# A change to a kernel

A Trainium2 kernel in raw Bass. Each change is traced through the code before it is run; then its result is given, and at the end why.

## The inputs

From the reference program:

~~~python
D_MODEL = 1024
BATCH = 1
SEQ = 256
DEPTH = 2
N_MIXERS = 2
N_A = (DEPTH + N_MIXERS - 1) // N_MIXERS
N_B = DEPTH // N_MIXERS
RWKV_HEAD = 64
RWKV_HEADS = D_MODEL // RWKV_HEAD
D_DECAY_LORA = max(32, int(round(1.8 * D_MODEL ** 0.5 / 32)) * 32)
D_AAA_LORA = max(32, int(round(1.8 * D_MODEL ** 0.5 / 32)) * 32)
D_MV_LORA = max(32, int(round(1.3 * D_MODEL ** 0.5 / 32)) * 32)
D_GATE_LORA = max(32, int(round(0.6 * D_MODEL ** 0.8 / 32)) * 32)
GN_EPS = RWKV_HEAD * 1e-5
ATT_HEADS = 16
ATT_HEAD_DIM = D_MODEL // ATT_HEADS
KV_LATENT = 128
IDX_HEADS = 8
IDX_DIM = 64
TOPK_MAX = 256
TOPK_DIV = 4
Q_BLOCK = 128
DSA_PROJ = ATT_HEADS * ATT_HEAD_DIM + KV_LATENT + IDX_HEADS * IDX_DIM + IDX_DIM + IDX_HEADS
REL_BUCKETS = 32
REL_MAX_DIST = 128
FFN_HIDDEN = -(-8 * D_MODEL // (3 * 256)) * 256
DEEPNORM_ALPHA = (2 * DEPTH) ** 0.25
DEEPNORM_BETA = (8 * DEPTH) ** -0.25
LN_EPS = 1e-5
DEPTH_2 = 4
N_MIXERS_2 = 3
N_FOX_LAYERS = (DEPTH_2 + 2) // 3
def setup_inputs(seed=0):
    out = dict(first_inputs(seed))
    for name, value in second_inputs(seed + 1).items():
        if name != "x":
            out[name + "_2"] = value
    return out
def setup_inputs(seed=0):
    import zlib
    import numpy as np
    out = dict(_drawn_inputs(seed))
    spreads = {}
    factors = {'rwkv_w1': 5.678,
     'rwkv_w2': 6.048,
     'rwkv_a1': 2.706,
     'rwkv_a2': 2.688,
     'rwkv_k_k': 5.525,
     'rwkv_k_a': 3.451,
     'rwkv_lnx_g': 4.338,
     'rwkv_lnx_b': 4.184,
     'dsa_kv_norm': 6.44,
     'fox_q_gain_2': 8.0,
     'fox_k_gain_2': 8.0,
     'gla_o_gain_2': 4.555,
     'gdn_o_gain_2': 5.702}
    for name, (base, spread) in spreads.items():
        noise = np.random.default_rng([zlib.crc32(name.encode()), seed]).standard_normal(out[name].shape)
        drawn = base * np.exp(spread * noise) if base else spread * noise
        out[name] = jnp.asarray(drawn.astype(out[name].dtype))
    for name, factor in factors.items():
        out[name] = (out[name] * factor).astype(out[name].dtype)
    return out
~~~

## The kernel

This version passes the check below. Parts that the changes do not touch are left out, as marked.

~~~python
from contextlib import ExitStack, contextmanager
import numpy as np
import concourse.bass as bass
from concourse import mybir
F32 = mybir.dt.float32
F32R = mybir.dt.float32r
U32 = mybir.dt.uint32
ALU = mybir.AluOpType
ACT = mybir.ActivationFunctionType
AX_X = mybir.AxisListType.X
P = 128
T = 256
NT = T // P
D = 1024
KD = D // P
COLS = 512
KG = 4
NRAW = 3
NSPL = 3
# ... lines 20 to 24 left out
def constants():
# ... lines 26 to 39 left out
    for i in range(NT):
        parts.append((f"causal{i}", np.where(key <= P * i + s, 0.0, NEG)))
    parts.append(("strict", np.where(t < s, 0.0, NEG)))
    parts.append(("incl_t", np.where(s <= t, 0.0, NEG)))
    parts.append(("gram_mask", np.concatenate([s < t, s <= t, s < t, s <= t], 1)))
    for n in range(7):
        low = ((s >> (n + 1)) == (t >> (n + 1))) & ((s >> n) & 1 == 1) & ((t >> n) & 1 == 0)
        parts.append((f"low{n}", low))
    for n in range(7):
        low = ((s >> (n + 1)) == (t >> (n + 1))) & ((s >> n) & 1 == 1) & ((t >> n) & 1 == 0)
        parts.append((f"up{n}", low.T))
    parts.append(("half0", s < mid))
    parts.append(("half1", s >= mid))
    parts.append(("mhalf", np.full((P, 32), -0.5)))
# ... lines 54 to 57 left out
    parts.append(("buckets", np.arange(P)[:, None] == bucket[None, :]))
    where, at = {}, 0
# ... lines 60 to 63 left out
class Core:
    def __init__(self, nc, a, ctx):
        self.nc, self.a, self.ctx = nc, a, ctx
        self.names = 0
        _, self.where = constants()
        ncon = sum(w for _, w in self.where.values())
        base = 16640
        end = 229344
        self.at = base
        self.x = self.fixed("x_res", [P, NT, D])
        self.con = self.fixed("con", [P, ncon])
        self.cols = self.fixed("cols", [P, 384])
        self.gates = self.fixed("gates", [P, D])
        self.condz = self.fixed("condz", [P, KD, 32])
        self.modc = self.fixed("modc", [P, 2, 6 * KD])
        self.raw = self.fixed("w_raw", [P, NRAW, KG, COLS])
        self.s0 = self.at
        top = end // 32 * 32
        size = NSPL * KG * COLS * 4
        self.lo_at, self.hi_at = top - size, top - 2 * size
        self.htl_at = self.hi_at - 8192
# ... lines 85 to 89 left out
        self.hi_done = ctx.enter_context(nc.semaphore("w_hi_done"))
        self.lo_done = ctx.enter_context(nc.semaphore("w_lo_done"))
        self.used = ctx.enter_context(nc.semaphore("w_split_used"))
        self.direct = ctx.enter_context(nc.semaphore("w_raw_used"))
        self.loaded = ctx.enter_context(nc.semaphore("x_and_consts_loaded"))
        self.stored = ctx.enter_context(nc.semaphore("out_stored"))
# ... lines 96 to 101 stand in the diff
        t = self.nc.alloc_sbuf_tensor_at(name, shape, dt, offset=self.at)
        self.at += -(-n // 32) * 32
        return t
    def place(self, name, shape, offset, dt=F32):
        n = int(np.prod(shape[1:])) * 4
        assert offset + n <= 229344, (name, offset, n)
        self.names += 1
        return self.nc.alloc_sbuf_tensor_at(f"{name}_{self.names}", shape, dt, offset=offset)
    def split_rings(self):
        return (self.place("w_hi", [P, NSPL, KG, COLS], self.hi_at, F32R),
                self.place("w_lo", [P, NSPL, KG, COLS], self.lo_at, F32R))
    def act_pair(self, at_hi=None, n=KD):
        hi = self.hth_at if at_hi is None else at_hi
        return (self.place("act_hi", [P, n, T], hi, F32R),
                self.place("act_lo", [P, n, T], hi + n * T * 4, F32R))
    def c(self, name, rows=P):
        at, w = self.where[name]
        return self.con[0:rows, at:at + w]
    def plan(self, name, w, blocks, direct=False):
        ktot = w.shape[0] // P
        job = []
        for cols in blocks:
# ... lines 124 to 126 left out
            for k0 in range(0, ktot, KG):
                nk = min(KG, ktot - k0)
                g = len(self.chunks)
                kind = sum(c["direct"] == direct for c in self.chunks)
                self.chunks.append(dict(g=g, slot=g % NRAW, direct=direct, idx=kind, k0=k0, nk=nk,
                                        width=width, w=w, cols=cols))
                blk.append(self.chunks[-1])
            job.append(blk)
        self.jobs.setdefault(name, []).extend(job)
    def landed(self, c):
        return 16 * sum(len(d["cols"]) for d in self.chunks[:c["g"] + 1] if d["slot"] == c["slot"])
    def issue(self, sp, upto):
        upto = min(upto, len(self.chunks))
        while self.issued < upto:
            c = self.chunks[self.issued]
            if c["g"] >= NRAW:
                old = self.chunks[c["g"] - NRAW]
                sp.wait_ge(self.direct if old["direct"] else self.lo_done, old["idx"] + 1)
                if not old["direct"]:
                    sp.wait_ge(self.hi_done, old["idx"] + 1)
            at = 0
            for c0, n in c["cols"]:
                src = c["w"][c["k0"] * P:(c["k0"] + c["nk"]) * P, c0:c0 + n].rearrange("(k p) n -> p k n", p=P)
# ... lines 150 to 156 stand in the diff
            act.wait_ge(self.used, c["idx"] - NSPL + 1)
# ... lines 158 to 163 stand in the diff
            dve.wait_ge(self.used, c["idx"] - NSPL + 1)
        self.nc.vector.tensor_tensor(lo[:, s, 0:c["nk"], 0:c["width"]], self.raw[:, c["slot"], 0:c["nk"], 0:c["width"]],
                                     hi[:, s, 0:c["nk"], 0:c["width"]].bitcast(F32), ALU.subtract).then_inc(self.lo_done, 1)
    def mm_block(self, pe, blk, hi, lo, xh, xl, out, ready=None):
        nc = self.nc
        for c in blk:
# ... lines 170 to 172 left out
            s, w = c["idx"] % NSPL, c["width"]
            for t in range(NT):
                for j in range(c["nk"]):
# ... lines 176 to 179 left out
                    nc.tensor.matmul(out(t)[:, 0:w], xh[:, k, tok], hi[:, s, j, 0:w], start=first, stop=False)
                    nc.tensor.matmul(out(t)[:, 0:w], xh[:, k, tok], lo[:, s, j, 0:w], start=False, stop=False)
                    r = nc.tensor.matmul(out(t)[:, 0:w], xl[:, k, tok], hi[:, s, j, 0:w], start=False, stop=last)
# ... lines 183 to 211 left out
SH1, SC1, GT1, SH2, SC2, GT2 = range(6)
def stage_init(core, early):
# ... lines 214 to 216 left out
    with core.stage("init") as (block, sem):
# ... lines 218 to 235 left out
        def _(pe):
            pe.wait_ge(sem("ident"), 16)
            pe.wait_ge(sem("rows"), 16 * 7)
            for i, n in enumerate((88, P, 96)):
# ... lines 240 to 242 left out
        def _(act):
            act.wait_ge(sem("turned"), 1)
            for i, n in enumerate((88, P, 96)):
# ... lines 246 to 255 left out
class Ada:
    def __init__(self, core, at, items, banks):
        self.core, self.items, self.banks = core, items, banks
        self.part = [core.place("ada_part", [P, COLS], at + 2048 * i) for i in range(2)]
    def pe_sums(self, pe, sem, n):
        core, ps = self.core, self.core.ps
# ... lines 262 to 264 left out
        for c in core.jobs[f"ada{l}"][b]:
            pe.wait_ge(core.wsem[c["slot"]], core.landed(c))
            for j in range(c["nk"]):
                k = c["k0"] + j
                r = core.nc.tensor.matmul(ps[32 * j:32 * j + 32, self.banks[0], :], core.condz[:, k, :],
                                          core.raw[:, c["slot"], j, :], start=(k < KG), stop=(k >= KG))
            r.then_inc(core.direct, 1)
    def pe_turn(self, pe, sem, n):
        core, ps = self.core, self.core.ps
# ... lines 274 to 280 left out
    def act_part(self, act, sem, n):
        core = self.core
        l, b = self.items[n]
        act.wait_ge(core.direct, core.jobs[f"ada{l}"][b][-1]["idx"] + 1)
# ... lines 285 to 287 left out
    def dve_cols(self, dve, sem, n):
        core = self.core
# ... lines 290 to 293 left out
        core.nc.vector.scalar_tensor_tensor(core.modc[:, l, nb * b:nb * b + nb], core.ps[:, self.banks[1], 0:nb], one,
                                            core.cols[:, ADA_B + 48 * l + nb * b:ADA_B + 48 * l + nb * b + nb],
                                            ALU.add, ALU.add).then_inc(sem("ada_cols"), 1)
# ... lines 297 to 338 left out
class Source:
    def __init__(self, core, kind, at, src=None, scale=None, ln=None, mod=None):
        self.core, self.kind, self.src, self.scale, self.ln, self.mod = core, kind, src, scale, ln, mod
        self.hi, self.lo = core.act_pair()
# ... lines 343 to 357 left out
    def pool(self, pool, sem):
        nc, core = self.core.nc, self.core
# ... lines 360 to 363 left out
        if self.kind == "ln":
# ... lines 365 to 368 left out
            for t in range(NT):
                pool.wait_ge(sem("xg"), t + 1)
                nc.gpsimd.tensor_tensor(core.x[:, t, :], core.x[:, t, :], self.gb[:, 1, :], ALU.add).then_inc(sem("xgb"), 1)
    def dve_norm(self, dve, sem):
        nc, core = self.core.nc, self.core
        if self.kind == "ln":
# ... lines 375 to 380 left out
            for t in range(NT):
                dve.wait_ge(sem("mv"), t + 1)
                nc.vector.tensor_scalar(self.ve[:, t:t + 1], self.mv[:, t, 1:2], LN_EPS, None, ALU.add).then_inc(sem("ve"), 1)
# ... lines 384 to 389 left out
            nc.vector.tensor_tensor(self.bs, self.sc, column(core, ml, sh), ALU.add).then_inc(sem("gs"), 1)
# ... lines 391 to 393 left out
        elif self.kind == "rms":
            for t in range(NT):
                dve.wait_ge(sem("ss"), t + 1)
                nc.vector.tensor_scalar(self.ve[:, t:t + 1], self.ss[:, t:t + 1], 1.0 / D, RMS_EPS, ALU.mult, ALU.add).then_inc(sem("ve"), 1)
    def act_squares(self, act, sem):
        nc, core = self.core.nc, self.core
# ... lines 400 to 404 left out
        nc, core = self.core.nc, self.core
# ... lines 406 to 411 left out
    def pe(self, pe, sem):
        nc, core, ps = self.core.nc, self.core, self.core.ps
        frm = {"plain": self.src, "rms": core.x, "ln": self.xn if self.kind == "ln" else None}[self.kind]
# ... lines 415 to 422 left out
    def act_hi(self, act, sem, b):
# ... lines 424 to 426 left out
        if self.kind == "plain":
            nc.scalar.copy(self.hi[:, 2 * b:2 * b + 2, :], frm).then_inc(sem("xhi"), 2)
            return
        for j in range(2):
            k = 2 * b + j
            if self.kind == "ln":
                r = nc.scalar.activation(self.hi[:, k, :], frm[:, j, :], ACT.Identity, scale=self.gs[:, k:k + 1], bias=self.bs[:, k:k + 1])
            else:
                r = nc.scalar.activation(self.hi[:, k, :], frm[:, j, :], ACT.Copy, scale=self.scale[:, k:k + 1])
            r.then_inc(sem("xhi"), 1)
    def dve_lo(self, dve, sem, b):
# ... lines 438 to 441 left out
        if self.kind == "plain":
            nc.vector.tensor_tensor(self.lo[:, two, :], frm, self.hi[:, two, :].bitcast(F32), ALU.subtract).then_inc(sem("xlo"), 2)
        elif self.kind == "rms":
            for j in range(2):
                k = 2 * b + j
                nc.vector.scalar_tensor_tensor(self.lo[:, k, :], frm[:, j, :], self.scale[:, k:k + 1], self.hi[:, k, :].bitcast(F32),
                                               ALU.mult, ALU.subtract).then_inc(sem("xlo"), 1)
        else:
            for j in range(2):
                k = 2 * b + j
                nc.vector.tensor_scalar(self.full[:, k, :], frm[:, j, :], self.gs[:, k:k + 1], self.bs[:, k:k + 1],
                                        ALU.mult, ALU.add).then_inc(sem("xfull"), 1)
            dve.wait_ge(sem("xfull"), 2 * b + 2)
            nc.vector.tensor_tensor(self.lo[:, two, :], self.full[:, two, :], self.hi[:, two, :].bitcast(F32), ALU.subtract).then_inc(sem("xlo"), 2)
# ... lines 456 to 466 left out
    def dve_lead(self, dve, sem, split):
# ... lines 468 to 471 left out
            self.dve_lo(dve, sem, b)
            if b == 1:
                split(1)
# ... lines 475 to 481 stand in the diff
    made = isinstance(src, Source)
    xh, xl = (src.hi, src.lo) if made else src
    chunks = [c for blk in job for c in blk]
    hi, lo = core.split_rings()
    ends = {blk[-1]["idx"]: n for n, blk in enumerate(job)}
    with core.stage(name) as (block, sem):
        def steady(eng, who, split, lead):
            due, done = [], 0
            if lead is not None:
                lead(lambda m: split(chunks[m]))
                done = 3
            def take(n):
                if on == who:
                    eng.wait_ge(core.used, job[n][-1]["idx"] + 1)
# ... lines 496 to 502 stand in the diff
                    split(c)
                if c["idx"] in ends:
                    due.append(ends[c["idx"]])
# ... lines 506 to 508 left out
        def _(sp):
            if made:
                src.sync(sp, sem)
            if ("sync", 0) in side:
                side["sync", 0](sp, sem)
            core.issue(sp, chunks[-1]["g"] + 1 + NRAW)
        @block.tensor
        def _(pe):
            if made:
                src.pe(pe, sem)
            for n, blk in enumerate(job):
                if n >= 2:
                    pe.wait_ge(sem("taken"), per_block * (n - 1))
                core.mm_block(pe, blk, hi, lo, xh, xl, lambda t: core.ps[:, 2 * (n % 2) + t, :],
                              src.ready(pe, sem) if made and n == 0 else None)
                if ("pe", n) in side:
                    side["pe", n](pe, sem)
        @block.scalar
        def _(act):
            steady(act, "act", lambda c: core.split_hi(act, hi, c),
                   (lambda split: src.act_lead(act, sem, split)) if made else None)
        @block.vector
        def _(dve):
            steady(dve, "dve", lambda c: core.split_lo(dve, hi, lo, c),
                   (lambda split: src.dve_lead(dve, sem, split)) if made else None)
        if made or ("pool", 0) in side:
            @block.gpsimd
            def _(pool):
                if made:
                    src.pool(pool, sem)
                if ("pool", 0) in side:
                    side["pool", 0](pool, sem)
def copy_out(core, dst, src):
    def evac(act, n, out, sem):
        if src.kind == "rms":
            act.wait_ge(sem("rstd"), 1)
        for t in range(NT):
            scale = src.rs[:, t:t + 1] if src.kind == "rms" else 1.0
            core.nc.scalar.activation(dst(n, t), out(t), ACT.Copy, scale=scale).then_inc(sem("taken"), 1)
    return evac
def residual_out(core, gated, at):
    nc = core.nc
    tmp = core.place("gy", [P, D // COLS, NT, COLS], at) if gated else None
    def evac(dve, n, out, sem):
        cols = slice(n * COLS, n * COLS + COLS)
        if gated:
            dve.wait_ge(sem("gates"), n + 1)
        for t in range(NT):
            if not gated:
                nc.vector.tensor_tensor(core.x[:, t, cols], core.x[:, t, cols], out(t), ALU.add).then_inc(sem("taken"), 1)
            else:
                nc.vector.tensor_tensor(tmp[:, n, t, :], out(t), core.gates[:, cols], ALU.mult).then_inc(sem("taken"), 1)
        if gated:
            dve.wait_ge(sem("taken"), n * NT + NT)
            nc.vector.scalar_tensor_tensor(core.x[:, :, cols], core.x[:, :, cols], ALPHA, tmp[:, n, :, :],
                                           ALU.mult, ALU.add).then_inc(sem("res"), 1)
    return evac
def gate_sides(core, l, part):
    nc, ps = core.nc, core.ps
    cols = column(core, l, part)
    def spread(pe, sem):
        for h in range(2):
            for j in range(4):
                k = 4 * h + j
                r = nc.tensor.matmul(ps[:, 4 + h, j * P:j * P + P], cols[:, k:k + 1].broadcast_to([P, P]), core.c("ident"), start=True, stop=True)
            r.then_inc(sem("spread"), 1)
    def copied(act, sem):
        for h in range(2):
            act.wait_ge(sem("spread"), h + 1)
            nc.scalar.copy(core.gates[:, h * COLS:h * COLS + COLS], ps[:, 4 + h, :]).then_inc(sem("gates"), 1)
    return {("pe", 0): spread, ("act", 0): copied}
def stage_ln(core, name, l, i):
# ... lines 581 to 587 left out
    with core.stage(name) as (block, sem):
# ... lines 589 to 597 left out
        def _(dve):
# ... lines 599 to 601 left out
            for t in range(NT):
# ... lines 603 to 605 left out
                nc.vector.tensor_scalar(ve[:, t:t + 1], mv[:, t, 1:2], LN_EPS, None, ALU.add).then_inc(sem("ve"), 1)
# ... lines 607 to 609 left out
                nc.vector.tensor_scalar(xc[:, t, :], core.x[:, t, :], mv[:, t, 0:1], rs[:, t:t + 1],
                                        ALU.subtract, ALU.mult).then_inc(sem("xc"), 1)
            dve.wait_ge(sem("xc"), 2)
# ... lines 613 to 619 stand in the diff
    hi, lo = core.split_rings()
    act_s = core.place("ffn_s", [P, 2, NT, T], at)
    h_s = core.place("ffn_h", [P, 2, NT, T], at + 4096)
    nb = len(job)
    with core.stage(f"ffn_in{l}") as (block, sem):
        @block.sync
        def _(sp):
            src.sync(sp, sem)
            core.issue(sp, chunks[-1]["g"] + 1 + NRAW)
# ... lines 629 to 641 left out
        def _(pe):
            src.pe(pe, sem)
            for n, blk in enumerate(job):
                if n >= 2:
                    pe.wait_ge(sem("h"), NT * (n - 1))
                core.mm_block(pe, blk, hi, lo, src.hi, src.lo, lambda t: ps[:, 2 * (n % 2) + t, :], src.ready(pe, sem) if n == 0 else None)
# ... lines 648 to 651 left out
        def _(act):
# ... lines 653 to 658 left out
            def high(n):
                act.wait_ge(sem("hturn"), n + 1)
                nc.scalar.copy(gh[:, 2 * n:2 * n + 2, :], ps[:, 4 + n % 2, :].rearrange("p (k t) -> p k t", t=T)).then_inc(sem("ghi"), 1)
            src.act_lead(act, sem, lambda m: core.split_hi(act, hi, chunks[m]))
            for m, c in enumerate(chunks):
                if m >= 3:
                    core.split_hi(act, hi, c)
                if m >= 3 and m % 2 == 1:
# ... lines 667 to 674 stand in the diff
            def up(n):
                for t in range(NT):
                    dve.wait_ge(sem("silu"), NT * n + t + 1)
# ... lines 678 to 681 left out
            def low(n):
                dve.wait_ge(sem("ghi"), n + 1)
                nc.vector.tensor_tensor(gl[:, 2 * n:2 * n + 2, :], ps[:, 4 + n % 2, :].rearrange("p (k t) -> p k t", t=T),
                                        gh[:, 2 * n:2 * n + 2, :].bitcast(F32), ALU.subtract).then_inc(sem("glo"), 1)
            src.dve_lead(dve, sem, lambda m: core.split_lo(dve, hi, lo, chunks[m]))
            for m, c in enumerate(chunks):
                if m >= 3:
                    core.split_lo(dve, hi, lo, c)
                if m >= 3 and m % 2 == 1:
# ... lines 691 to 706 stand in the diff
    with core.stage("store") as (block, sem):
        @block.sync
        def _(sp):
# ... lines 710 to 713 left out
class RwkvMemory:
    def __init__(self, core):
        o = core.s0
        self.r, self.k, self.v, self.lw, self.a, self.g = (
            core.place(n, [P, NT, D], o + 8192 * i) for i, n in enumerate(("r", "k", "v", "lw", "a", "g")))
        self.free = o + 6 * 8192
def mix(core, dve, sem, m, dx, h, xs):
    for k in range(KD):
        mu = core.cols[:, MU + m * KD + k:MU + m * KD + k + 1]
        core.nc.vector.scalar_tensor_tensor(xs[:, k, :], dx[:, k, :], mu, h[:, k, :], ALU.mult, ALU.add).then_inc(sem("xs"), 1)
def stage_rwkv_in(core, m, h, dx, xs, low_w):
# ... lines 725 to 727 left out
    chunks = [c for blk in job for c in blk]
    per = len(chunks) // 3
    used = lambda n: chunks[n]["idx"] + 1
    hi, lo = core.split_rings()
    xh, xl = core.act_pair()
    part = [slice(q * KG, q * KG + KG) for q in range(2)]
    with core.stage("rwkv_in") as (block, sem):
        def steps(split, taken, operand, mixed):
            for n in range(len(chunks) + NSPL):
                if n % per == 0 and n < len(chunks):
# ... lines 738 to 741 left out
                if n > per and n < len(chunks) and n % per in (1, 2):
                    operand(n // per, n % per - 1)
                if n >= NSPL + 1 and (n - NSPL) % 2 == 1:
                    taken((n - NSPL) // 2)
                if n < len(chunks):
                    split(chunks[n])
        @block.sync
        def _(sp):
# ... lines 750 to 753 left out
            core.issue(sp, chunks[-1]["g"] + 1 + NRAW)
            sp.wait_ge(sem("low_w"), 48)
        @block.tensor
        def _(pe):
            for n, blk in enumerate(job):
                if n >= 2:
                    pe.wait_ge(sem("taken"), NT * (n - 1))
                ready = (lambda k: pe.wait_ge(sem("xlo"), n // 2 * 2 + k // KG)) if n % 2 == 0 else None
                core.mm_block(pe, blk, hi, lo, xh, xl, lambda t: ps[:, 2 * (n % 2) + t, :], ready)
        @block.scalar
        def _(act):
            def operand(i, q):
                act.wait_ge(sem("xs"), KD * i + KG * q + KG)
# ... lines 767 to 769 left out
            def taken(n):
                act.wait_ge(core.used, used(2 * n + 1))
                for t in range(NT):
                    dst = (m.r, m.k, m.v)[n // 2][:, t, n % 2 * COLS:n % 2 * COLS + COLS]
                    nc.scalar.copy(dst, ps[:, 2 * (n % 2) + t, :]).then_inc(sem("taken"), 1)
            steps(lambda c: core.split_hi(act, hi, c), taken, operand, lambda i: None)
        @block.vector
        def _(dve):
# ... lines 778 to 790 left out
            steps(lambda c: core.split_lo(dve, hi, lo, c), lambda n: None, operand, mixed)
            mixed(3)
def stage_rwkv_lora(core, m, w, h, dx, xs, low_w, at):
# ... lines 794 to 807 left out
    with core.stage("rwkv_lora") as (block, sem):
        @block.sync
        def _(sp):
            def load(dst, src):
                sp.dma_start(dst, src).then_inc(sem("weights"), 16)
# ... lines 813 to 869 left out
        def _(act):
# ... lines 871 to 877 left out
            for u in range(12):
                i, t, c = u // 4, u // 2 % 2, u % 2
                act.wait_ge(sem("up"), u + 1)
                dst = (m.a, m.lw, m.g)[i][:, t, c * COLS:c * COLS + COLS]
                nc.scalar.activation(dst, ps[:, 4 + u % 4, :], ACT.Copy if i == 2 else ACT.Sigmoid).then_inc(sem("up_out"), 1)
# ... lines 883 to 941 left out
    def __init__(self, core, at, upper=False):
        self.core, self.ps, self.upper = core, core.ps, upper
# ... lines 944 to 990 left out
        nc, core = self.core.nc, self.core
# ... lines 992 to 1169 left out
def finish_step(core, m, w, dve, sem, t, i, made):
# ... lines 1171 to 1180 left out
    elif i == 2:
        r = v.tensor_tensor(by_head(Y), by_head(Y), bc_in(mean, 64), ALU.add)
# ... lines 1183 to 1186 left out
    elif i == 5:
        r = v.tensor_scalar(var, var, 1.0 / 64, GN_EPS, ALU.mult, ALU.add)
# ... lines 1189 to 1195 left out
    elif i == 8:
        r = v.tensor_tensor(Y, Y, rows[:, 1, :], ALU.add)
    elif i == 9:
        if not made:
            dve.wait_ge(sem("bonus"), 1)
        r = v.tensor_tensor(Y, Y, w["bv"][:, t, :], ALU.add)
# ... lines 1202 to 1217 left out
def rwkv(core, later):
# ... lines 1219 to 1242 left out
    at = m.free
# ... lines 1244 to 1247 left out
    at = part
# ... lines 1249 to 1262 left out
    w["fin"] = core.place("fin", [P, D], fin_at)
    for t in range(NT):
        half = len(later) // 2
# ... lines 1266 to 1272 stand in the diff
TOPK = 64
DSA_N = D + LAT + IH * 64 + 64 + IH
# ... lines 1275 to 1290 left out
        src = bass.AP(tensor=a["bias_rows"].tensor, offset=0, ap=[[1, P], [2 * T, AH], [1, T]])
# ... lines 1292 to 1310 left out
def stage_dsa_prepare(core, w):
# ... lines 1312 to 1315 left out
    with core.stage("dsa_prepare") as (block, sem):
# ... lines 1317 to 1359 left out
        def _(dve):
            dve.wait_ge(sem("ss"), 2)
            nc.vector.tensor_scalar(st[:, 2:4], st[:, 0:2], 1.0 / LAT, RMS_EPS, ALU.mult, ALU.add).then_inc(sem("ms"), 1)
# ... lines 1363 to 1370 left out
def stage_dsa_select(core, w):
    nc, ps = core.nc, core.ps
    score, relu, work, top, sel = w["score"], w["relu"], w["work"], w["top"], w["sel"]
    with core.stage("dsa_select") as (block, sem):
# ... lines 1375 to 1405 left out
        def _(dve):
            link = Link(dve, sem("dve"))
            for t in range(NT):
                nk = P * (t + 1)
                for h in range(IH):
# ... lines 1411 to 1415 left out
                    nc.vector.scalar_tensor_tensor(score[:, t, 0:nk], relu[:, n % 4, 0:nk], w["wi"][:, t, h:h + 1], other,
                                                   ALU.mult, ALU.add).then_inc(sem("sum"), 1)
# ... lines 1418 to 1426 left out
def stage_dsa_attend(core, w):
# ... lines 1428 to 1430 left out
    with core.stage("dsa_attend") as (block, sem):
# ... lines 1432 to 1470 left out
        def _(pool):
            for n, (t, g) in enumerate(units):
# ... lines 1473 to 1475 left out
                nc.gpsimd.tensor_tensor(bm[:, n % 2, :, 0:nk], w["bias"][:, 4 * g:4 * g + 4, T - nk:T],
                                        bc_out(w["sel"][:, t, 0:nk], 4), ALU.add).then_inc(sem("bm"), 1)
        @block.vector
        def _(dve):
            def top(n):
# ... lines 1481 to 1486 left out
                for j in range(4):
                    nc.vector.tensor_tensor_reduce(out=lg[:, n % 2, j, 0:nk],
                                                   in0=ps[:, 2 * (n % 2) + j // 2, (j % 2) * T:(j % 2) * T + nk],
                                                   in1=bm[:, n % 2, j, 0:nk], scale=1.0, scalar=-3.0e38,
                                                   op0=ALU.add, op1=ALU.max, accum_out=mx[:, 4 * n + j:4 * n + j + 1]).then_inc(sem("max"), 1)
# ... lines 1492 to 1503 left out
            for n, (t, g) in enumerate(units):
# ... lines 1505 to 1531 left out
def dsa(core):
    at = core.s0
# ... lines 1534 to 1546 left out
    src = Source(core, "ln", at, ln=(0, 1), mod=(1, SH1, SC1))
    stage_project(core, "dsa_in", src,
                  copy_out(core, lambda b, t: w["proj"][:, t, b * COLS:min(b * COLS + COLS, DSA_N)], src), "act", side=bias_sides(core, w))
    at = keep
# ... lines 1551 to 1559 left out
    at = part
    for name, shape in (("lg", [P, 2, 4, T]), ("bm", [P, 2, 4, T]), ("mx", [P, 64]), ("sm", [P, 64]), ("pt", [P, NT, 4, P]),
                        ("ol", [P, 4, P])):
# ... lines 1563 to 1569 stand in the diff
    nc, a, ps = core.nc, core.a, core.ps
    st, sq, gains, fb, lf, tmp = w["st"], w["sq"], w["gains"], w["fb"], w["lf"], w["tmp"]
    by_head = lambda x: x[:, :, :].rearrange("p i (h j) -> p (i h) j", j=P)
# ... lines 1573 to 1575 left out
    side = {}
    def on(eng, n):
        def add(fn):
            side[eng, n] = fn
        return add
    @on("sync", 0)
# ... lines 1582 to 1585 left out
    @on("dve", 1)
    def _(dve, sem):
        dve.wait_ge(sem("fb"), 16)
        dve.wait_ge(sem("taken"), NT)
        nc.vector.tensor_tensor(lf[:, :, :], w["f"][:, :, :], bc_out(fb[:, :], NT), ALU.add).then_inc(sem("f"), 1)
# ... lines 1591 to 1596 left out
    @on("act", 1)
# ... lines 1598 to 1602 left out
    @on("dve", 2)
# ... lines 1604 to 1607 left out
    @on("pe", 1)
# ... lines 1609 to 1622 left out
    def sums(s):
        def fn(dve, sem):
# ... lines 1625 to 1627 left out
            nc.vector.tensor_scalar(st[:, 32 + 16 * s:48 + 16 * s], st[:, 16 * s:16 * s + 16], 1.0 / P, RMS_EPS, ALU.mult, ALU.add).then_inc(sem("ms"), 1)
        return fn
    @on("pool", 0)
# ... lines 1631 to 1661 left out
    for s in range(2):
        side["act", 2 + 2 * s] = squares(s)
        side["dve", 3 + 2 * s] = sums(s)
        side["dve", 4 + 2 * s] = norm(s)
        side["pe", 5 + 2 * s] = turn(s)
        side["act", 5 + 2 * s] = turned(s)
    return side
def stage_fox_attend(core, w, i):
# ... lines 1670 to 1673 left out
    with core.stage(f"fox{i}_attend") as (block, sem):
# ... lines 1675 to 1701 left out
        def _(pe):
            pe.wait_ge(sem("ntri"), 2)
            logits(pe, 0)
            for n, (t, g) in enumerate(units):
# ... lines 1706 to 1718 left out
        def _(dve):
            nc.vector.tensor_copy(w["ntri"][:, 0:P], core.c("neg_tri")).then_inc(sem("ntri"), 1)
            nc.vector.memset(w["ntri"][:, P:T], -1.0).then_inc(sem("ntri"), 1)
            def top(n):
# ... lines 1723 to 1727 left out
                for j in range(4):
                    nc.vector.tensor_tensor_reduce(out=lg[:, n % 2, j, 0:nk],
                                                   in0=ps[:, 2 * (n % 2) + j // 2, (j % 2) * T:(j % 2) * T + nk],
                                                   in1=core.c(f"causal{t}")[:, 0:nk], scale=1.0, scalar=-3.0e38,
                                                   op0=ALU.add, op1=ALU.max, accum_out=mx[:, 4 * n + j:4 * n + j + 1]).then_inc(sem("max"), 1)
# ... lines 1733 to 1748 left out
            for n, (t, g) in enumerate(units):
# ... lines 1750 to 1759 left out
        def _(act):
            nc.scalar.activation(w["z"][:, :, :], w["z"][:, :, :], ACT.Silu).then_inc(sem("z"), 1)
            for n, (t, g) in enumerate(units):
# ... lines 1763 to 1768 left out
def fox(core, layer, i):
    at = core.s0
# ... lines 1771 to 1779 left out
    def dst(b, t):
# ... lines 1781 to 1783 left out
    def dst(b, t):
# ... lines 1785 to 1788 left out
                        ("grow", [2, P]), ("ntri", [P, T]), ("qt", [P, KD, T]), ("kt", [P, KD, T])):
        put(name, shape)
# ... lines 1791 to 1801 stand in the diff
def gla_sides(core, w, i):
    nc, a, ps = core.nc, core.a, core.ps
    q, k, gl, la, tmp = w["q"], w["k"], w["gl"], w["la"], w["tmp"]
    ep, en, qt, kt, glt, up = w["ep"], w["en"], w["qt"], w["kt"], w["glt"], w["up"]
    side = {}
    def on(eng, n):
        def add(fn):
            side[eng, n] = fn
        return add
    @on("sync", 0)
# ... lines 1812 to 1814 left out
    @on("dve", 0)
    def _(dve, sem):
        nc.vector.memset(gl[:, :, 16:17], 1.0).then_inc(sem("one"), 1)
    @on("pe", 1)
    def _(pe, sem):
        pe.wait_ge(sem("one"), 1)
        pe.wait_ge(sem("taken"), NT)
        for t in range(NT):
            r = nc.tensor.transpose(ps[0:17, 4, t * P:t * P + P], gl[:, t, :], core.c("ident"))
        r.then_inc(sem("glt_mm"), 1)
    @on("act", 1)
# ... lines 1826 to 1828 left out
    @on("pe", 2)
# ... lines 1830 to 1834 left out
    @on("dve", 2)
# ... lines 1836 to 1842 left out
    @on("act", 3)
# ... lines 1844 to 1850 left out
    @on("dve", 3)
# ... lines 1852 to 1855 left out
    @on("pe", 4)
# ... lines 1857 to 1864 left out
    @on("act", 4)
# ... lines 1866 to 1872 left out
    @on("dve", 4)
# ... lines 1874 to 1879 left out
    @on("pe", 5)
# ... lines 1881 to 1889 left out
    @on("act", 5)
# ... lines 1891 to 1894 left out
    return side
def stage_gla_tiles(core, w, i):
# ... lines 1897 to 1899 left out
    with core.stage(f"gla{i}_tiles") as (block, sem):
# ... lines 1901 to 1916 left out
                pe.wait_ge(sem("at"), t + 1)
# ... lines 1918 to 1939 left out
        def _(dve):
# ... lines 1941 to 1946 left out
                                          ps[:, t, :].rearrange("p (h t) -> p h t", t=P)).then_inc(sem("at"), 1)
# ... lines 1948 to 1954 left out
            nc.vector.tensor_scalar(st[:, 8:16], st[:, 0:8], 1.0 / LV, RMS_EPS, ALU.mult, ALU.add).then_inc(sem("ms"), 1)
# ... lines 1956 to 1961 left out
def gla(core, layer, i):
    at = core.s0
# ... lines 1964 to 1972 left out
    put("gl", [P, NT, 17])
    put("o", [P, NT, D])
    def dst(b, t):
# ... lines 1976 to 1979 left out
        return w["gl"][:, t, 0:16]
    def dst(b, t):
        if b == 0:
            return w["gl"][:, t, 0:16]
# ... lines 1984 to 1986 left out
    for name, shape in (("glt", [17, T]), ("up", [17, COLS]), ("la", [P, NT, COLS]), ("tmp", [P, NT, COLS]), ("ep", [P, NT, COLS]),
                        ("en", [P, NT, COLS]), ("across", [P, LH]), ("qt", [P, LH, T]), ("kt", [P, LH, T])):
        put(name, shape)
# ... lines 1990 to 2001 stand in the diff
GDN_N = CONV_N + VH * P + 2 * VH
CK = CONV_N // P
def gdn_sides(core, w, i):
    nc, ps = core.nc, core.ps
    u, ut, acc = w["u"], w["ut"], w["acc"]
    side = {}
# ... lines 2008 to 2023 left out
    def conv(dve, sem, c):
# ... lines 2025 to 2029 left out
        for j in range(4):
            for k in range(4):
# ... lines 2032 to 2036 left out
                else:
                    dve.wait_ge(sem("taps"), 12 * c + 4 * (j - 1) + k + 1)
                    r = nc.vector.scalar_tensor_tensor(acc[:, c % 2, k, :], ut[:, c % 2, k, j:j + T], tap, acc[:, c % 2, k, :], ALU.mult, ALU.add)
# ... lines 2040 to 2066 left out
    for c in range(5):
        side["pe", c + 2] = step("pe", c, turn, (back,))
        side["act", c + 2] = step("act", c, turned, (silu, backed))
        if c < 4:
            side["dve", c + 2] = lambda dve, sem, c=c: conv(dve, sem, c)
    return side
def stage_gdn_prepare(core, w, i):
# ... lines 2074 to 2076 left out
    with core.stage(f"gdn{i}_prepare") as (block, sem):
# ... lines 2078 to 2103 left out
        def _(dve):
            link = Link(dve, sem("dve"))
            dve.wait_ge(sem("vec"), 32)
            link(nc.vector.tensor_tensor(sc[:, 0, :, :], ab[:, :, 0:VH], bc_out(vec[:, 1, :], NT), ALU.add))
# ... lines 2108 to 2112 left out
            nc.vector.tensor_scalar(st[:, 16:32], st[:, 0:16], RMS_EPS, None, ALU.add).then_inc(sem("ss"), 1)
# ... lines 2114 to 2133 left out
                r = nc.tensor.matmul(ps[:, 7, 16 + 8 * t:24 + 8 * t], core.c("after"), g[:, t, :], start=True, stop=True)
# ... lines 2135 to 2169 left out
def stage_gdn_tile(core, w, i, t):
# ... lines 2171 to 2174 left out
    with core.stage(f"gdn{i}_tile{t}") as (block, sem):
# ... lines 2176 to 2263 left out
        def _(dve):
            for c in range(4):
                dve.wait_ge(sem("diff"), c + 1)
                dst, mask = (dec, "strict") if c < 2 else (dect, "incl_t")
                nc.vector.tensor_tensor(dst[:, 4 * (c % 2):4 * (c % 2) + 4, :], heads(ps[:, 2 + c, :]), bc_out(core.c(mask), 4),
                                        ALU.add).then_inc(sem("masked"), 1)
# ... lines 2270 to 2280 left out
            def pause(n):
# ... lines 2282 to 2284 left out
                if t and n in (0, 2):
                    dve.wait_ge(sem("from_state"), n // 2 + 1)
                    dst, scale = ((rhs, w["begc"]), (qs, w["egc"]))[n // 2]
                    for c in range(2):
                        hs = slice(4 * c, 4 * c + 4)
                        nc.vector.tensor_tensor(dst[:, hs, :], heads(ps[:, c, :]), bc_in(scale[:, t, hs], P), ALU.mult).then_inc(sem("ks"), 1)
# ... lines 2291 to 2299 left out
            for c in range(2):
# ... lines 2301 to 2304 left out
                else:
                    nc.vector.tensor_tensor(out, heads(ps[:, 6 + c, :]), qs[:, hs, :], ALU.add).then_inc(sem("o"), 1)
# ... lines 2307 to 2319 left out
def gdn(core, layer, i):
    at = core.s0
# ... lines 2322 to 2330 left out
    def dst(b, t):
# ... lines 2332 to 2336 left out
    def dst(b, t):
# ... lines 2338 to 2350 left out
    src = Source(core, "rms", at, scale=core.cols[:, NORM_W + layer * KD:NORM_W + layer * KD + KD])
    stage_project(core, f"gdn_in{i}", src, copy_out(core, dst, src), "act", side=gdn_sides(core, w, i))
    at = part
# ... lines 2354 to 2360 left out
        put(name, shape)
    w["inv"] = Inverse(core, at, upper=True)
    assert at + 12288 <= core.s2
# ... lines 2364 to 2370 stand in the diff
    b = blocks(n)
    return b[-1:] + b[:-1]
def plan_mod(core, items):
    for l, b in items:
        core.plan(f"ada{l}", core.a["ada_w"][l], [(b * COLS, COLS)], direct=True)
def plan_weights(core, first, later):
# ... lines 2377 to 2379 left out
    on = core.on
    for l in range(2):
        if on(f"mix{l}") and l == 0:
            for i, n in enumerate("rkv"):
                core.plan(f"rwkv_{n}", a["rwkv_w_rkv"][0, i], blocks(D))
            plan_mod(core, later)
            core.plan("rwkv_out", a["rwkv_w_out"][0], blocks(D))
        elif on(f"mix{l}"):
            core.plan("dsa_in", a["dsa_w_in"][0], blocks(DSA_N))
            core.plan("dsa_out", a["dsa_w_out"][0], blocks(D))
        if on(f"ffn{l}"):
            core.plan(f"ffn_in{l}", a["ffn_w_in"][l], ffn_cols)
            core.plan(f"ffn_out{l}", a["ffn_w_out"][l], blocks(D))
    for layer in range(4):
        if on(f"sec{layer}"):
# ... lines 2395 to 2398 left out
def program(nc, a, only=None):
    with ExitStack() as ctx:
        core = Core(nc, a, ctx)
        core.on = lambda what: only is None or what in only.split("+")
        mod = [(l, n) for l in range(2) for n in range(6 * D // COLS)]
        wanted = [(l, n) for l, n in mod if core.on(f"mix{l}") or core.on(f"ffn{l}")]
        if core.on("mix0"):
            first, later = mod[0:2 * D // COLS], mod[2 * D // COLS:]
        else:
            first, later = wanted, []
        plan_weights(core, first, later)
# ... lines 2410 to 2412 left out
        if core.on("mix0"):
            rwkv(core, later)
        if core.on("ffn0"):
            ffn(core, 0)
        if core.on("mix1"):
            dsa(core)
        if core.on("ffn1"):
            ffn(core, 1)
            stage_ln(core, "ln11", 1, 1)
        for layer in range(4):
            if core.on(f"sec{layer}"):
# ... lines 2424 to 2448 left out
~~~

## The check

Each version is built for the chip and then run in the instruction-level simulator with its race detector on. The run must end, and the outputs must be finite and agree with the reference within bounds. A version can fail by a data race, a semaphore race, a deadlock, NaN or inf, wrong values, a read of memory that it has not written, or a refusal by the build. The simulator fills memory that was never written with NaN and refuses most reads of bytes that still belong to an earlier tile.

## Change 1, to the kernel above

~~~diff
--- before.py
+++ after.py
@@ -96,6 +96,7 @@
         self.numbers, self.cleared = list(nc.free_semaphores), []
         self.chunks, self.jobs = [], {}
         self.issued = 0
+        self.hi_made, self.lo_made = set(), set()
         self.at_end = False
     def fixed(self, name, shape, dt=F32):
         n = int(np.prod(shape[1:])) * 4
@@ -150,7 +151,17 @@
                 sp.dma_start(self.raw[:, c["slot"], 0:c["nk"], at:at + n], src).then_inc(self.wsem[c["slot"]], 16)
                 at += n
             self.issued += 1
+    def ahead(self, c, n):
+        out = []
+        for d in self.chunks[c["g"] + 1:c["g"] + 1 + n]:
+            if d["direct"]:
+                break
+            out.append(d)
+        return out
     def split_hi(self, act, hi, c):
+        if c["g"] in self.hi_made:
+            return
+        self.hi_made.add(c["g"])
         s = c["idx"] % NSPL
         act.wait_ge(self.wsem[c["slot"]], self.landed(c))
         if c["idx"] >= NSPL:
@@ -158,6 +169,9 @@
         self.nc.scalar.copy(hi[:, s, 0:c["nk"], 0:c["width"]],
                             self.raw[:, c["slot"], 0:c["nk"], 0:c["width"]]).then_inc(self.hi_done, 1)
     def split_lo(self, dve, hi, lo, c):
+        if c["g"] in self.lo_made:
+            return
+        self.lo_made.add(c["g"])
         s = c["idx"] % NSPL
         dve.wait_ge(self.hi_done, c["idx"] + 1)
         if c["idx"] >= NSPL:
@@ -475,7 +489,7 @@
         split(2)
         if self.kind == "rms":
             self.dve_norm(dve, sem)
-def stage_project(core, name, src, evac, on, per_block=NT, side=None):
+def stage_project(core, name, src, evac, on, per_block=NT, side=None, ahead=0):
     nc = core.nc
     job = core.jobs[name]
     side = side or {}
@@ -496,7 +510,7 @@
                     evac(eng, n, lambda t: core.ps[:, 2 * (n % 2) + t, 0:job[n][0]["width"]], sem)
                 if (who, n) in side:
                     side[who, n](eng, sem)
-            for m, c in enumerate(chunks):
+            for m, c in enumerate(chunks + core.ahead(chunks[-1], ahead)):
                 while due and c["idx"] - NSPL >= job[due[0]][-1]["idx"]:
                     take(due.pop(0))
                 if m >= done:
@@ -613,7 +627,7 @@
             nc.vector.tensor_tensor(xc[:, :, :], xc[:, :, :], bc_out(gb[:, 0, :], NT), ALU.mult).then_inc(sem("xg"), 1)
             dve.wait_ge(sem("xg"), 1)
             nc.vector.tensor_tensor(core.x[:, :, :], xc[:, :, :], bc_out(gb[:, 1, :], NT), ALU.add).then_inc(sem("x"), 1)
-def stage_ffn_in(core, l, src, gh, gl, at):
+def stage_ffn_in(core, l, src, gh, gl, at, ahead):
     nc, ps = core.nc, core.ps
     job = core.jobs[f"ffn_in{l}"]
     chunks = [c for blk in job for c in blk]
@@ -667,8 +681,13 @@
                     gate((m - 3) // 2)
                     if m >= 5:
                         high((m - 5) // 2)
+            later = core.ahead(chunks[-1], ahead)
+            for c in later[:2]:
+                core.split_hi(act, hi, c)
             gate(nb - 1)
             high(nb - 2)
+            for c in later[2:]:
+                core.split_hi(act, hi, c)
             high(nb - 1)
         @block.vector
         def _(dve):
@@ -691,16 +710,22 @@
                     up((m - 3) // 2)
                     if m >= 5:
                         low((m - 5) // 2)
+            later = core.ahead(chunks[-1], ahead)
+            for c in later[:2]:
+                core.split_lo(dve, hi, lo, c)
             up(nb - 1)
             low(nb - 2)
+            for c in later[2:]:
+                core.split_lo(dve, hi, lo, c)
             low(nb - 1)
 def ffn(core, l):
     gh = core.place("ffn_gh", [P, F // P, T], core.s0, F32R)
     gl = core.place("ffn_gl", [P, F // P, T], core.s0 + 22528, F32R)
     at = core.s0 + 2 * 22528
     src = Source(core, "ln", at, ln=(l, 0), mod=(l, SH2, SC2))
-    stage_ffn_in(core, l, src, gh, gl, at + 24576 + 256)
-    stage_project(core, f"ffn_out{l}", (gh, gl), residual_out(core, True, at), "dve", side=gate_sides(core, l, GT2))
+    stage_ffn_in(core, l, src, gh, gl, at + 24576 + 256, 3)
+    stage_project(core, f"ffn_out{l}", (gh, gl), residual_out(core, True, at), "dve", side=gate_sides(core, l, GT2),
+                  ahead=2 + l)
 def stage_store(core):
     nc, a = core.nc, core.a
     core.at_end = True
@@ -1266,7 +1291,7 @@
         stage_rwkv_tile(core, m, w, t, later[t * half:t * half + half])
     stage_rwkv_finish(core, m, w, 1)
     stage_project(core, "rwkv_out", Source(core, "plain", None, src=m.r), residual_out(core, True, m.free), "dve",
-                  side=gate_sides(core, 0, GT1))
+                  side=gate_sides(core, 0, GT1), ahead=2)
 AH = 16
 LAT = 128
 IH = 8
@@ -1563,7 +1588,7 @@
         put(name, shape)
     stage_dsa_attend(core, w)
     stage_project(core, "dsa_out", Source(core, "plain", None, src=w["o"]), residual_out(core, True, core.s0), "dve",
-                  side=gate_sides(core, 1, GT1))
+                  side=gate_sides(core, 1, GT1), ahead=2)
 FH = 8
 FOX_N = 4 * D + FH
 def fox_sides(core, w, i):
@@ -1791,11 +1816,11 @@
     src = Source(core, "rms", at, scale=core.cols[:, NORM_W + layer * KD:NORM_W + layer * KD + KD])
     w["sq"] = src.xn
     assert at + SOURCE_BYTES <= core.s1
-    stage_project(core, f"fox_in{i}", src, copy_out(core, dst, src), "act", side=fox_sides(core, w, i))
+    stage_project(core, f"fox_in{i}", src, copy_out(core, dst, src), "act", side=fox_sides(core, w, i), ahead=3)
     for name, shape in (("lg", [P, 2, 4, T]), ("mx", [P, 32]), ("sm", [P, 32]), ("pt", [P, 2, NT, 4, P])):
         put(name, shape)
     stage_fox_attend(core, w, i)
-    stage_project(core, f"fox_out{i}", Source(core, "plain", None, src=w["o"]), residual_out(core, False, None), "dve")
+    stage_project(core, f"fox_out{i}", Source(core, "plain", None, src=w["o"]), residual_out(core, False, None), "dve", ahead=2)
 LH = 4
 LV = 256
 GLA_N = 3 * D + 16
@@ -1990,12 +2015,12 @@
     part = at
     assert at + SOURCE_BYTES <= core.s1
     src = Source(core, "rms", at, scale=core.cols[:, NORM_W + layer * KD:NORM_W + layer * KD + KD])
-    stage_project(core, f"gla_in{i}", src, copy_out(core, dst, src), "act", side=gla_sides(core, w, i))
+    stage_project(core, f"gla_in{i}", src, copy_out(core, dst, src), "act", side=gla_sides(core, w, i), ahead=3)
     at = part
     for name, shape in (("at", [P, NT, LH, P]), ("state", [P, LH, LV]), ("sq", [P, NT, D]), ("rows", [P, LV]), ("st", [P, 16])):
         put(name, shape)
     stage_gla_tiles(core, w, i)
-    stage_project(core, f"gla_out{i}", Source(core, "plain", None, src=w["o"]), residual_out(core, False, None), "dve")
+    stage_project(core, f"gla_out{i}", Source(core, "plain", None, src=w["o"]), residual_out(core, False, None), "dve", ahead=2)
 QH = 4
 VH = 8
 CONV_N = 2 * QH * P + VH * P
@@ -2364,7 +2389,7 @@
     for t in range(NT):
         stage_gdn_tile(core, w, i, t)
     stage_gdn_finish(core, w, i, 1)
-    stage_project(core, f"gdn_out{i}", Source(core, "plain", None, src=w["o"]), residual_out(core, False, None), "dve")
+    stage_project(core, f"gdn_out{i}", Source(core, "plain", None, src=w["o"]), residual_out(core, False, None), "dve", ahead=2)
 def blocks(n, at=0):
     return [(at + c, min(COLS, n - c)) for c in range(0, n, COLS)]
 def in_blocks(n):
~~~

### Trace

1. Hunks in order.
- `Core.__init__` gains the Python sets `hi_made` and `lo_made`.
- `ahead(c, n)` returns up to n chunks after c and stops at a direct one.
- `split_hi` and `split_lo` return early for a chunk already split.
- `stage_project` takes `ahead` and lengthens the `steady` loop.
- `stage_ffn_in` splits two later chunks before `gate(nb-1)`/`up(nb-1)`, and the rest before `high(nb-1)`/`low(nb-1)`.
- Call values: ffn_in 3; ffn_out 2+l; rwkv_out, dsa_out, fox_out, gla_out and gdn_out 2; fox_in and gla_in 3. dsa_in, gdn_in and rwkv_in stay at 0.
- Touched state: rings `w_hi`/`w_lo` (3 slots), `w_raw` (3 slots), `hi_done`, `lo_done`, `used`, `wsem`. No PSUM bank changes.

2. Are the early chunks loaded? Both stages call `core.issue(sp, chunks[-1]["g"] + 1 + NRAW)`, so loads reach g = last+3. The load for last+3 waits for `lo_done` and `hi_done` of chunk last, which the same stage makes. At most 3 chunks are taken ahead, so every `wsem` wait has its DMA issued.

3. Can a later load into the same raw slot overwrite an early chunk, or fill its count? The load of g+3 waits for `lo_done` and `hi_done` at `old["idx"] + 1`. Only the split of g raises them that far. The split waits for `landed(c)`, the full multiple of 16 for that slot, before the copy. The Trainium skill's DMA page warns that two transfers sharing a semaphore can satisfy a partial count. Here the next chunk in a slot cannot start before the previous one is split, and `landed` sums every piece of every chunk in that slot through c. This closes.

4. Ring slots. For idx = L+1, L+2, L+3 (L the job's last idx), `wait_ge(self.used, idx - 2)` asks for L-1, L and L+1. The last is the count after all the job's chunks, so no early split needs work from the next stage. The lo split of the slot's former tenant came before the PE use of it, so `used` also orders the hi overwrite after that read. `split_lo` waits for `hi_done` at idx+1 before reading hi.

5. Is anything split twice or not at all? The sets are separate for the two engines and each key is g. In a next stage that is given a `Source`, `lead` calls `split(chunks[m])` for m = 0..2. With ahead=2, m=0 and 1 return and m=2 is split. Increments stay one per chunk in idx order, so the cumulative counts hold. The early return drops the `wsem` and `hi_done` waits with the instructions they guard; no later instruction on that engine reads those bytes for that chunk.

6. `steady` on an out projection with D rows: 2 blocks, 4 chunks, ahead=2. m=0..3 split own chunks. At m=4, idx-3 equals idx of block 0's last chunk (m=1), so `take(0)` runs first: act copies gates after `spread`, and dve waits for `gates` 1. PE has block 0 and `spread` with no wait on these takes. The split m=4 needs `used` through chunk 1, and m=5 through chunk 2; block 1 has n=1, so no `taken` wait. `ends` lacks the later idx values, so no block is invented. The tail after the loop is left out; block 1 remains due, as both blocks did before.

7. `steady` on ffn_out: 22 k-tiles, 6 chunks a block, 12 in all. For l=1, ahead=3. `take(0)` comes at m=8. m=12 needs chunk 9 used, m=13 chunk 10. At m=14, idx-3 is the last chunk, so dve does `take(1)`, which needs only `used` 12 and `gates` 2. Both are reachable.

8. fox_in: 9 blocks, 18 chunks, ahead=3. m=16 takes block 6, m=18 block 7, m=20 block 8. PE block 8 waits for `taken` 2*7, given by blocks 0..6, done at m=16. m=18 needs block 7 used; m=19 needs chunk 16, the first of block 8. The side `("pe", 7)` sits before block 8 in PE order, and its visible partners sit at dve 6 and act 7, both taken before m=19. Their bodies are left out, but the take order is unchanged. gla_in has 7 blocks and sides through 5, with the same spacing.

9. ffn_in: 11 blocks, m to 21. At m=21 act does gate(9), high(8) and dve up(9), low(8). later[0] needs chunk 19 used, later[1] chunk 20. PE block 10 waits for `h` 2*9 = 18, met by up(8). later[2] needs chunk 21 used, which needs no gate(10). Does PE's turn code between blocks ask for more? Its lines are left out; high(8)/low(8) already precede the new waits, so turns through 8 must have been possible, and only turn 9 or 10 could matter. Turn 9 needs up(9), already queued. No printed line forms a cycle.

10. Does a stage in between overwrite the rings? Rings start at `hi_at` = 229344 - 49152 = 180192. fox_attend puts `lg` 8192 + `mx`, `sm` 256 + `pt` 8192 = 16640 bytes from the same `at` for which `at + SOURCE_BYTES <= core.s1` was asserted. ffn's Source spans 24576+256 bytes by its offset, but the asserted `SOURCE_BYTES` is 16384+256, which these bytes fill exactly, so this ends below them. gla_tiles restarts at `part`: 4096+4096+8192+1024+64 = 17472 bytes, 832 past that span, and the 16384 bytes between `s1` and `hi_at` hold them. gdn, whose `Inverse` goes up to `s2`, has no early split at gdn_in; nor do dsa_in and rwkv_in.

11. After ffn_out1 comes `stage_ln("ln11")`. Its buffers `xc` and `gb` are 8192 bytes each, but their addresses are left out. After the other out projections the next stage that is printed is the consumer, which reserves the rings itself.

12. Does the new handle for the rings matter? Each stage's `split_rings` places F32R tensors with the same shape at the same addresses, so slot s has the same bytes for writer and reader. Widths come from the chunk itself. At the last fox_out the slice is empty, and `chunks + []` is legal. The copy to F32R on ScalarE and the subtract on VectorE are unchanged instructions on SBUF.

13. Weighing: no fault was found in counts, slots or order. The riskiest access is the ring content held across fox_attend and gla_tiles, closed by `assert at + SOURCE_BYTES <= core.s1` for the 16640 bytes, and for the 17472 bytes by that assert with the 16384 bytes between `s1` and `hi_at`. What remains open is the unseen addresses in stage_ln and the unseen PE turns. The forecast is a pass.

Verdict before the run: it passes the check (chance of passing: 86 in 100).

### Result

The version read memory that it had not written, or went out of bounds.

~~~text
RuntimeError: Attempt to read data for sbuf tensor w_hi_70_3570 (id: 82) accessed memory that's potentially conflicting with
  - w_hi_60_3322 (line 110, 
~~~

## Trying a fix

The message, cut after "line 110,", refuses a read through `w_hi_70_3570` because its bytes still belong to `w_hi_60_3322`. Each `split_rings()` call runs `place`, which makes a new tensor at `hi_at`. The placement count makes 60 likely the handle of `rwkv_out` and 70 that of `ffn_in0`. With `ahead=2`, `rwkv_out` writes the next stage's first two chunks through its own handle. In the next stage `hi_made` makes `split_hi` return, so nothing writes them through the new handle, and `mm_block` reads them there. Step 12 compared only addresses. The early return plus `ahead` set this off; `w_lo` has the same slip, as does every stage boundary crossed by early splits. A repair can keep one pair of tensors; `split_rings` is the single source of all of them.

~~~diff
--- before.py
+++ after.py
@@ -98,4 +98,5 @@
         self.issued = 0
         self.hi_made, self.lo_made = set(), set()
+        self.rings = None
         self.at_end = False
     def fixed(self, name, shape, dt=F32):
@@ -110,6 +111,8 @@
         return self.nc.alloc_sbuf_tensor_at(f"{name}_{self.names}", shape, dt, offset=offset)
     def split_rings(self):
-        return (self.place("w_hi", [P, NSPL, KG, COLS], self.hi_at, F32R),
-                self.place("w_lo", [P, NSPL, KG, COLS], self.lo_at, F32R))
+        if self.rings is None:
+            self.rings = (self.place("w_hi", [P, NSPL, KG, COLS], self.hi_at, F32R),
+                          self.place("w_lo", [P, NSPL, KG, COLS], self.lo_at, F32R))
+        return self.rings
     def act_pair(self, at_hi=None, n=KD):
         hi = self.hth_at if at_hi is None else at_hi
~~~

Writer and reader now share one `w_hi` and one `w_lo`, so early chunks stay readable at every later stage. Addresses, counts and waits are unchanged. Tensors such as `Inverse` may reuse these bytes between stages, but `gdn_in`, `dsa_in` and `rwkv_in` take nothing ahead, and the next splits rewrite each slot before it is read. The risk left is a fault hidden behind this one: the unseen addresses in `stage_ln`, or a wait cycle in the left-out turns. A pass is likely. Chance of passing: 87 in 100.

The patched version passed the check.

The run confirms that one pair of tensors satisfies the ownership check; it does not identify the two stages, a guess at left-out placements, and the patched version was not run on a chip. The patch only quiets the check: instructions, addresses and waits stay, and no overlap is given up. "Step 12 compared only addresses" is false: the step also names shape, widths and instructions. `w_raw` is already allocated once, so no other printed place needs mending.

## Why change 1 failed

The deciding rule is the check's own: it "refuses most reads of bytes that still belong to an earlier tile". Before the change each stage wrote every ring slot through its own handle before reading it, so a new tensor per stage did no harm.

Both handles have the same offset, shape and dtype, and for the likely pair no printed line writes the rings in between, so by the code only the checker objects.

The trace in hindsight. Step 12 went wrong: "Each stage's `split_rings` places F32R tensors with the same shape at the same addresses, so slot s has the same bytes for writer and reader." Equal bytes were taken as enough, and the stated ownership rule was never tested. `self.names += 1` beside `alloc_sbuf_tensor_at` in `place` showed a new tensor per stage.

Step 11 also passed over the fault: that the consumer "reserves the rings itself" was offered as reassurance, although that reservation separates reader from writer. Of what the early return drops, step 5 weighed the waits and the counts, but not the write through the new stage's own tensor. Step 13 named the address spans as the riskiest access; the 180192, 16640 and 17472 bytes recount correctly but answer another question. The load and slot arithmetic of steps 2 and 4 holds, and the patched version leaves it as it was.

To carry over. When a change lets one stage fill a buffer that a later stage reads, check that both use the same tensor object; a fresh allocation at the same address, with its write skipped, fails this checker's ownership rule for most reads.
